# A change to a kernel

A Trainium2 kernel in raw Bass. Each change is traced through the code before it is run; then its result is given, and at the end why.

## The inputs

From the reference program:

~~~python
D_MODEL = 1024
BATCH = 1
SEQ = 256
DEPTH = 1
MEM_LEN = 256
N_MIXERS = 4
GROUP_WIDTH = D_MODEL // N_MIXERS
N_HEADS = 4
HEAD_DIM = GROUP_WIDTH // N_HEADS
GLA_KEY_DIM = HEAD_DIM // 2
GLA_LOWRANK = 16
GLA_GATE_NORM = 16.0
GDN_CONV = 4
CHUNK = 64
ROPE_BASE = 10000.0
XATTN_HEADS = 4
XATTN_HEAD_DIM = D_MODEL // XATTN_HEADS
D_FF = 2816
FFN_CONV = 3
EPS = 1e-6
IN_SPLITS = (
    GROUP_WIDTH, GROUP_WIDTH, GROUP_WIDTH, GROUP_WIDTH,
    GROUP_WIDTH, GROUP_WIDTH, GROUP_WIDTH, N_HEADS, N_HEADS, GROUP_WIDTH,
    N_HEADS * GLA_KEY_DIM, N_HEADS * GLA_KEY_DIM, GROUP_WIDTH, GLA_LOWRANK, GROUP_WIDTH,
    GROUP_WIDTH, GROUP_WIDTH, GROUP_WIDTH, GROUP_WIDTH,
)
IN_WIDTH = sum(IN_SPLITS)
DEPTH_2 = 2
GRID_W = 64
CTX_LEN = 256
D_FF_2 = 2752
N_MOD = 9
D_FOURIER = D_MODEL // 2
FOURIER_CH = 128
FOURIER_GROUPS = D_FOURIER // FOURIER_CH
D_SGU = D_MODEL // 2
SGU_CH = 128
SGU_GROUPS = D_SGU // SGU_CH
CHUNK_2 = 128
HEAD_DIM_2 = 128
N_KV_HEADS = 2
def setup_inputs(seed=0):
    out = dict(first_inputs(seed))
    for name, value in second_inputs(seed + 1).items():
        if name != "x":
            out[name + "_2"] = value
    return out
def setup_inputs(seed=0):
    import zlib
    import numpy as np
    out = dict(_drawn_inputs(seed))
    spreads = {}
    factors = {'gdn_norm_w': 8.0,
     'gla_gk_bias': 8.0,
     'gla_norm_w': 8.0,
     'hgrn_norm_w': 8.0,
     'xattn_norm_w': 8.0,
     'mem_norm_w': 8.0,
     'ffn_norm_w': 3.953,
     'final_norm_w': 2.733,
     'ctx_2': 3.536,
     'g_ffn1_2': 5.278,
     'g_mix_2': 4.672,
     'g_ffn2_2': 5.176,
     'g_v_2': 8.0,
     'b_s_2': 8.0,
     'g_q_2': 8.0,
     'g_k_2': 8.0}
    for name, (base, spread) in spreads.items():
        noise = np.random.default_rng([zlib.crc32(name.encode()), seed]).standard_normal(out[name].shape)
        drawn = base * np.exp(spread * noise) if base else spread * noise
        out[name] = __import__('jax').numpy.asarray(drawn.astype(out[name].dtype))
    for name, factor in factors.items():
        out[name] = (out[name] * factor).astype(out[name].dtype)
    return out
~~~

## The kernel

This version passes the check below. Parts that the changes do not touch are left out, as marked.

~~~python
from contextlib import ExitStack
import numpy as np
import concourse.bass as bass
from concourse import mybir
F32 = mybir.dt.float32
F32R = mybir.dt.float32r
I32 = mybir.dt.int32
ACT = mybir.ActivationFunctionType
ALU = mybir.AluOpType
AX_X = mybir.AxisListType.X
P = 128
T = 256
D = 1024
KT = D // P
SLOTS = 3
CHUNK = 2048
EPS = 1e-6
# ... lines 18 to 30 left out
MODS_BEHIND = {
    "w_in_g": {3: (12, 2)},
    "wk": {3: (1, 1)},
    "wq": {3: (3, 2)},
# ... lines 35 to 48 stand in the diff
    return MODS_BEHIND.get(name, {}).get(c, (0, 1))[0]
class Job:
    def __init__(self, name, base, n, size, dram, packed_last=None):
        self.name, self.base, self.n, self.size, self.dram, self.packed_last = name, base, n, size, dram, packed_last
# ... lines 53 to 60 left out
class Step:
    def __init__(self, job, c):
        self.job, self.c = job, c
        self.g = job.base + c
        self.slot = self.g % SLOTS
        self.bank = 2 * self.slot
def steps(job):
    return [Step(job, c) for c in range(job.n)]
def build(nc, io, plan):
    jobs = {}
    sizes, sources = [], []
    for name, n, size, dram in plan:
        job = jobs[name] = Job(name, len(sizes), n, size, dram, io.get(f"{name}_last"))
# ... lines 74 to 79 left out
    for g in range(total):
        loads.append(("main", g))
        count = mods_after.get(g, 0)
# ... lines 83 to 86 left out
    with ExitStack() as ctx:
        def sb(name, shape, dt=F32, scope=ctx):
            return scope.enter_context(nc.sbuf_tensor(name, shape, dt))
        def sem(name):
            return ctx.enter_context(nc.semaphore(name))
        psum = ctx.enter_context(nc.psum_tensor("psum", [P, 8, 512], F32))
        raw = sb("raw", [P, SLOTS, CHUNK])
        w_hi = sb("w_hi", [P, SLOTS, CHUNK], F32R)
        w_lo = sb("w_lo", [P, SLOTS, CHUNK], F32R)
        xc = sb("xc", [P, KT, 2 * T])
        xn_hi = sb("xn_hi", [P, KT, 2 * T], F32R)
        xn_lo = sb("xn_lo", [P, KT, 2 * T], F32R)
        small = sb("small", [P, io["small"].shape[1]])
        ident = sb("ident", [P, P])
        ones = sb("ones", [P, P])
        rot = sb("rot", [P, P])
        row_sums = sb("row_sums", [P, 32])
        work = sb("work", [P, 8192])
        nrm = work[:, 0:KT * 2 * T].rearrange("p (k t) -> p k t", k=KT)
        rstd = sb("rstd", [P, 2 * T])
        mean = sb("mean", [P, 2 * T])
        mods = sb("mods", [P, 144, 2])
        gains = sb("gains", [P, 6, KT])
        scales = sb("scales", [P, 6, KT, 2])
# ... lines 111 to 114 left out
        X = slice(0, T)
        C = slice(T, 2 * T)
        XC = slice(0, 2 * T)
        cols = io["cols"]
        def col(name, k=0):
            return small[:, cols[name] + k:cols[name] + k + 1]
# ... lines 121 to 125 left out
        chunk_done = sem("chunk_done")
        evacuated = sem("evacuated")
        mod_act, mod_used, mod_rows, mod_turned, mod_taken, mod_scaled = (sem(x) for x in (
            "mod_inputs", "mod_chunk_used", "mod_rows_out", "mod_turned", "mod_columns_taken", "mod_scales"))
        def landed(load):
            at = place[load]
# ... lines 132 to 145 left out
        def split_hi(act, g):
            if g >= total:
                return
            slot, size = g % SLOTS, sizes[g]
# ... lines 150 to 153 left out
        def split_lo(dve, g):
            if g >= total:
                return
            slot, size = g % SLOTS, sizes[g]
            dve.wait_ge(hi_ready, g + 1)
            dve.tensor_tensor(w_lo[:, slot, 0:size], raw[:, raw_slot(("main", g)), 0:size], w_hi[:, slot, 0:size].bitcast(F32),
                              ALU.subtract).then_inc(lo_ready, 1)
# ... lines 161 to 163 left out
        def bank_free(pe, s):
            if s.g >= SLOTS:
                pe.wait_ge(evacuated, s.g + 1 - SLOTS)
        def three_passes(pe, out, lhs, rhs, first, last, group=False):
            (lh, ll), (rh, rl) = lhs, rhs
# ... lines 169 to 188 stand in the diff
                    after_chunk(s.c)
        def pe_token_major(pe, job, span, after_tile=None):
            for s in steps(job):
                bank_free(pe, s)
                pe.wait_ge(lo_ready, s.g + 1)
                for tt in range((span.stop - span.start) // P):
# ... lines 195 to 204 left out
        n_sq, n_added, n_sum, n_mean, n_guess, n_rstd, n_scaled, n_hi, n_lo = [sem(x) for x in (
            "norm_squares", "norm_squares_added", "norm_sums", "norm_mean", "norm_guess", "norm_rstd", "norm_scaled", "norm_hi", "norm_lo")]
        class Norm:
            made, scaled, split, squared, added = 0, 0, 0, 0, 0
            def __init__(self, span, scale, shift=None, out=None, tiles=1, direct=None, pool_low=False):
                self.pool_low = pool_low
                self.direct = direct or tiles
                self.tiles = tiles
                self.squared_base = Norm.squared
                Norm.squared += KT // tiles
                self.added_base = Norm.added
                Norm.added += KT - self.direct - 1
                self.j, self.span, self.scale, self.shift, self.out = Norm.made, span, scale, shift, out
                self.w = span.stop - span.start
                self.halves = self.w // T
                self.scaled_base, self.split_base = Norm.scaled, Norm.split
                Norm.made += 1
                Norm.scaled += KT * self.halves
                Norm.split += 0 if out is not None else KT * self.halves
# ... lines 224 to 226 left out
            def act_squares_after(self, act):
                def evac(s):
                    k = s.c * self.tiles
                    tile = slice(k, k + self.tiles)
                    act.wait_ge(evacuated, s.g + 1)
                    act.activation(nrm[:, tile, 0:self.w], xc[:, tile, self.span], ACT.Square).then_inc(n_sq, 1)
                return evac
# ... lines 234 to 239 left out
            def pe(self, pe):
                pe.wait_ge(n_added, self.added_base + KT - self.direct - 1)
                pe.matmul(psum[:, 6, 0:self.w], ones[:, :], nrm[:, 0, 0:self.w], start=True, stop=False)
                for k in range(KT - self.direct, KT):
                    pe.wait_ge(n_sq, self.squared_base + k // self.tiles + 1)
                    mm = pe.matmul(psum[:, 6, 0:self.w], ones[:, :], nrm[:, k, 0:self.w], start=False, stop=(k == KT - 1))
                mm.then_inc(n_sum, 1)
            def act_rest(self, act):
                self.act_guess(act)
                if self.out is None:
                    self.act_high(act, range(KT))
# ... lines 251 to 263 left out
            def dve(self, dve):
                self.dve_stats(dve)
                self.dve_scaled(dve, range(KT))
            def dve_stats(self, dve):
                m, r, j3 = mean[:, 0:self.w], rstd[:, 0:self.w], 3 * self.j
                tmp = work[:, 7168:7168 + self.w]
# ... lines 270 to 306 left out
            def ready(self, pe, k):
                pe.wait_ge(n_lo, self.split_base + (k + 1) * self.halves)
            def ready_at_first(self, pe):
                def before_k(s, k):
                    if s.c == 0:
                        self.ready(pe, k)
                return before_k
# ... lines 314 to 331 left out
            def __init__(self, eng, name):
                self.eng, self.name, self.n = eng, name, 0
# ... lines 334 to 344 left out
        def area(at, n, w=P):
# ... lines 346 to 373 left out
            o(dve.tensor_scalar(ang, ang, col("freq"), None, ALU.mult))
# ... lines 375 to 460 left out
        def newton(dve, o, y, v, tmp, result=None):
# ... lines 462 to 899 left out
        OSQ = [area(at, 2, T) for at in (768, 1792, 3072, 4608)]
        OSUM = [area(at, 2, T) for at in (1280, 0, 3584, 5120)]
        OTMP = [area(at, 2, T) for at in (2304, 2304, 4096, 5632)]
# ... lines 903 to 952 left out
        class Attention:
            units, heads_before = 0, 0
            def __init__(self, heads, parts, keys, q, k, v, scales=None, ready=None):
                self.heads, self.parts, self.keys, self.q, self.k, self.v = heads, parts, keys, q, k, v
                self.scale, self.scales, self.ready = (parts * P) ** -0.5, scales, ready
                self.u0, self.h0 = Attention.units, Attention.heads_before
                Attention.units += 2 * heads
                Attention.heads_before += heads
# ... lines 961 to 995 left out
            def act(self, act):
# ... lines 997 to 1007 left out
                for u in range(2 * self.heads):
# ... lines 1009 to 1011 left out
                    scale = self.scale if self.scales is None else self.scales[:, u:u + 1]
                    act.activation(PROB[u % 2][:, 0:self.keys], psum[:, SCORES[u % 3], 0:self.keys], ACT.Exp, scale=scale,
                                   bias=at_col[:, u % 2:u % 2 + 1], accum_out=at_col[:, 2 + u % 2:3 + u % 2]).then_inc(at_exp, 1)
# ... lines 1015 to 1020 left out
            def dve(self, dve):
# ... lines 1022 to 1027 left out
                def row_max(u):
                    dve.wait_ge(at_scores, self.u0 + u + 1)
                    top, bias = at_col[:, 4 + u % 2:5 + u % 2], at_col[:, u % 2:u % 2 + 1]
# ... lines 1031 to 1050 left out
        def win_pe(pe, job, c, before_k=None, midway=None):
# ... lines 1052 to 1054 left out
            n_tiles = 1 if job == "w_in_small" else 2
# ... lines 1056 to 1065 left out
        def win_evac(act, job, c):
            s = Step(jobs[job], c)
            act.wait_ge(chunk_done, s.g + 1)
            if job == "w_in_small":
                act.activation(zs[:, :], psum[:, s.slot, 0:T], ACT.Copy).then_inc(evacuated, 1)
            else:
                tile = WIN_TILES[job][c]
                act.activation(z[:, tile:tile + 2, :], one_bank(s.slot, T), ACT.Copy).then_inc(evacuated, 1)
        def run_act(act, job, evac, splits=True, counts=False):
            for s in steps(job):
                if splits:
                    split_hi(act, s.g + 2)
                if counts:
# ... lines 1079 to 1087 stand in the diff
                    dve.wait_ge(evacuated, job.base)
                    evac(s)
                if splits and last:
                    split_lo(dve, s.g + 2)
        def pairs_of(s, dst, w=2):
            return dst[:, s.c * w:s.c * w + w, :]
        def act_copy_to(act, dst, func=ACT.Copy, w=T):
            def evac(s):
                act.wait_ge(chunk_done, s.g + 1)
                act.activation(pairs_of(s, dst), psum[:, s.bank:s.bank + 2, 0:w], func).then_inc(evacuated, 1)
            return evac
        def act_tokens_to(act, dst, func=ACT.Copy):
            tiles = dst.shape[1]
            def evac(s):
                act.wait_ge(chunk_done, s.g + 1)
                at = s.c * 256
                out = dst[:, :, at:at + 256]
                got = psum[:, s.bank:s.bank + 2, :].rearrange("p b (n f) -> p (b n) f", f=256)[:, 0:tiles, :]
                act.activation(out, got, func).then_inc(evacuated, 1)
            return evac
        def dve_add_gated(dve, tiles, gate, halves):
            def evac(s):
                dve.wait_ge(chunk_done, s.g + 1)
                for n in range(tiles):
                    k = s.c * tiles + n
                    tile = slice(k, k + 1)
                    for h in range(halves):
                        t = slice(h * T, (h + 1) * T)
                        x, got = xc[:, tile, t], psum[:, s.bank + n:s.bank + n + 1, t]
                        if gate is None:
                            mm = dve.tensor_tensor(x, x, got, ALU.add)
                        else:
                            mm = dve.scalar_tensor_tensor(x, got, gate[:, tile, h], x, ALU.mult, ALU.add)
                mm.then_inc(evacuated, 1)
            return evac
# ... lines 1123 to 1127 left out
        h_lo = sb("h_lo", [P, HALF, 2 * T], F32R, scope=later)
        fbuf = [work[:, 4096 + i * 1024:4096 + (i + 1) * 1024].rearrange("p (n t) -> p n t", n=2) for i in range(SLOTS)]
        def packed(s):
            return s.job.packed_last is not None and s.c == s.job.n - 1
        class Feed:
            chunks = 0
            def __init__(self, name, norm, w, gate, conv=None):
# ... lines 1135 to 1151 stand in the diff
                        if s.c == 0 and k in (0, HALF - 1):
                            pe.wait_ge(ff_lo, base + (HALF - 1 if k == 0 else HALF))
# ... lines 1154 to 1160 stand in the diff
                    def evac(s):
                        b = fbuf[s.slot]
                        n = s.c + base
                        r = slice(0, HD if packed(s) else P)
                        act.wait_ge(chunk_done, s.g + 1)
                        if n >= 2:
                            act.wait_ge(ff_lo, n - 1)
                        if self.conv is None:
                            act.activation(b[r, 0, 0:self.w], psum[r, s.bank, 0:self.w], ACT.Silu).then_inc(ff_gate, 1)
                        else:
                            k = s.c + half * HALF
                            for i in range(2):
                                tap = col("ff_conv2", k + i * FF_TILES)
                                act.activation(b[:, i, 0:T], psum[:, s.bank + i, 0:T], ACT.Copy, scale=tap).then_inc(ff_tap, 1)
# ... lines 1175 to 1177 left out
                        act.wait_ge(evacuated, s.g + 1)
                        out = h_hi[r, s.c:s.c + 1, 0:self.w]
                        act.activation(out, b[r, 1:2, 0:self.w], ACT.Copy).then_inc(ff_hi, 1)
                        if not half and s.c == 6 and within_up is not None:
                            within_up()
                    run_act(act, job, evac, splits=self.conv is None)
# ... lines 1184 to 1190 stand in the diff
                    base, job = self.bases[half], jobs[f"{self.name}_up{half}"]
                    def evac(s):
                        b = fbuf[s.slot]
                        n = s.c + base
                        if self.conv is not None:
# ... lines 1196 to 1205 left out
                            up = b[:, 1, 0:T]
                        else:
                            up = psum[:, s.bank + 1, 0:self.w]
# ... lines 1209 to 1212 left out
                        if packed(s):
                            up = psum[:, s.bank, 0:self.w]
                        dve.tensor_tensor(b[r, 1, 0:self.w], b[r, 0, 0:self.w], up[up_r], ALU.mult).then_inc(evacuated, 1)
# ... lines 1216 to 1218 left out
                    if half and late is not None:
                        late()
                    add = dve_add_gated(dve, 1, self.gate, self.w // T)
                    def add_and(s):
                        add(s)
                        if not half and beside_down is not None:
# ... lines 1225 to 1231 stand in the diff
                    for s in steps(job):
                        if not half and s.c == 8 and within_up is not None:
                            within_up()
                        n = s.c + base
                        b = fbuf[s.slot]
# ... lines 1237 to 1240 left out
                        pool.tensor_tensor(lo, b[r, 1:2, 0:self.w], hi.bitcast(F32), ALU.subtract).then_inc(ff_lo, 1)
# ... lines 1242 to 1246 left out
        def mods_pe(pe, n):
            for m in range(mods_run[0], mods_run[0] + n):
                group, j = m // MOD_GROUP, m % MOD_GROUP
                if j == 0:
                    if m == 0:
                        pe.wait_ge(mod_act, 1)
                    else:
                        pe.wait_ge(mod_taken, group)
                pe.wait_ge(*landed(("mod", m)))
                for k in range(KT):
                    q = slice(32 * (k % 4), 32 * (k % 4) + 32)
                    mm = pe.matmul(psum[q, 7, 0:256], c_pad[:, k, C_AT - 2 * j:C_AT - 2 * j + 32],
                                   raw[:, raw_slot(("mod", m)), k * 256:(k + 1) * 256],
                                   start=(j == 0 and k < 4), stop=(j == MOD_GROUP - 1 and k >= 4), tile_position=(0, 32 * (k % 4)),
                                   skip_group_check=True)
                    if k >= 4:
                        mm.then_inc(mod_used, 1)
            mods_run[0] += n
        def mod_turn(pe):
            groups_turned[0] += 1
            pe.wait_ge(mod_rows, groups_turned[0])
            for n in range(2):
                mm = pe.matmul(psum[:, 7, 256 + 32 * n:288 + 32 * n], mrow[:, n * P:(n + 1) * P], row_sums[:, :], start=True, stop=True)
            mm.then_inc(mod_turned, 1)
        def mod_rows_out(dve):
            groups_rows[0] += 1
            dve.wait_ge(mod_used, 4 * MOD_GROUP * groups_rows[0])
            if groups_rows[0] > 1:
                dve.wait_ge(mod_turned, groups_rows[0] - 1)
            dve.tensor_copy(mrow[:, :], psum[:, 7, 0:256]).then_inc(mod_rows, 1)
        def mod_columns(dve):
            ln = groups_taken[0]
            groups_taken[0] += 1
            at = ln * 24
# ... lines 1281 to 1286 left out
            dve.wait_ge(mod_taken, ln + 1)
            dve.scalar_tensor_tensor(scales[:, ln, :, :], mods[:, at + 8:at + 16, :], 1.0,
                                     gains[:, ln, :].unsqueeze(2).to_broadcast([P, KT, 2]), ALU.add, ALU.mult).then_inc(mod_scaled, 1)
            if ln % 3 != 1:
                dve.tensor_scalar(mods[:, at + 16:at + 24, :], mods[:, at + 16:at + 24, :], 0.5, None, ALU.mult).then_inc(mod_scaled, 1)
# ... lines 1292 to 1297 stand in the diff
        class ContextNorm(Norm):
            def act_squares(self, act):
                act.wait_ge(ctx_in, 16)
                act.wait_ge(n_lo, ffn.split_base + KT)
                for k in range(0, KT, self.tiles):
                    act.activation(nrm[:, k:k + self.tiles, 0:T], xc[:, k:k + self.tiles, C], ACT.Square).then_inc(n_sq, 1)
        class FinalNorm(Norm):
            def __init__(self, scale, shift):
                super().__init__(X, scale, shift)
                self.w = 2 * T
            def act_squares_after(self, act):
                def evac(s):
                    act.wait_ge(evacuated, s.g + 1)
                    act.activation(nrm[:, s.c, 0:T], xc[:, s.c, X], ACT.Square, scale=col("final_norm_w", s.c)).then_inc(final_sq, 1)
                    act.activation(nrm[:, s.c, T:2 * T], xc[:, s.c, X], ACT.Square).then_inc(n_sq, 1)
                return evac
            def dve_stats(self, dve):
                m, r, j3 = mean[:, :], rstd[:, :], 3 * self.j
                tmp = work[:, 7168:7168 + 2 * T]
                dve.wait_ge(n_sum, self.j + 1)
                dve.tensor_scalar(m[:, C], psum[:, 6, C], 1.0 / D, EPS, ALU.mult, ALU.add).then_inc(final_mean, 1)
                dve.wait_ge(final_mean, 1)
                dve.scalar_tensor_tensor(m[:, X], m[:, C], D * EPS, psum[:, 6, X], ALU.mult, ALU.add).then_inc(n_mean, 1)
                dve.wait_ge(n_mean, self.j + 1)
                dve.wait_ge(n_guess, self.j + 1)
                dve.scalar_tensor_tensor(tmp, r, -0.5, r, ALU.mult, ALU.mult).then_inc(n_rstd, 1)
                dve.wait_ge(n_rstd, j3 + 1)
                dve.tensor_tensor(tmp, tmp, m, ALU.mult).then_inc(n_rstd, 1)
# ... lines 1326 to 1331 stand in the diff
        final_sq, final_mean, final_x, final_scale = (sem(x) for x in ("final_squares", "final_mean", "final_residual", "final_scale"))
        joint = small[:, cols["joint"]:cols["joint"] + KT]
        def final_gains(dve):
            w = small[:, cols["final_norm_w"]:cols["final_norm_w"] + KT]
            dve.scalar_tensor_tensor(joint, scales[:, 0, :, 0], D ** 0.5, w, ALU.mult, ALU.mult).then_inc(final_scale, 1)
            dve.wait_ge(final_scale, 1)
        def gate_of(ln):
            at = (ln // 3) * 72 + (ln % 3) * 24 + 16
            return mods[:, at:at + KT, :]
# ... lines 1341 to 1352 left out
        f_odd, f_clear = sem("fourier_odd_half"), sem("fourier_zeros")
        OUT_ORDER = (0, 1, 4, 5, 2, 6, 7, 3)
        OUT_READY = {0: 1, 1: 2, 4: 3, 2: 4, 6: 5, 3: 6}
        o_t = area(0, KT, 2 * T)
        mid = [area(4096 + i * 512, 2, T) for i in range(2)]
        vsq = work[:, 5120:7168].rearrange("p (n f) -> p n f", f=P)
        vst = work[:, 7168:7184]
        vst2, vst3 = work[:, 7184:7200], work[:, 7200:7216]
# ... lines 1361 to 1368 stand in the diff
            pe.wait_ge(evacuated, jobs["ab_u"].base + 1)
            pe.wait_ge(l0_tables_in, 16 * len(L0_TABLES))
            def channels(j):
# ... lines 1372 to 1399 left out
            for j in range(8):
# ... lines 1401 to 1406 left out
                    gating(1)
                if j in (2, 4, 6):
                    mods_pe(pe, 1)
# ... lines 1410 to 1416 stand in the diff
                act.dma_start(L0_TABLES[name][:], io[name]).then_inc(l0_tables_in, 16)
            run_act(act, jobs["ab_a"], act_copy_to(act, a_t, w=2 * T), counts=True)
            run_act(act, jobs["ab_v"], act_tokens_to(act, v_t, ACT.Gelu_apprx_tanh), counts=True)
            act.wait_ge(g_dve, 3)
            act.activation(vst2, vst, ACT.Abs_reciprocal_sqrt).then_inc(g_act, 1)
# ... lines 1422 to 1457 left out
            odd_out(6)
            fourier_high(2)
            odd_out(7)
# ... lines 1461 to 1468 stand in the diff
            run_dve(dve, jobs["ab_v"], None)
            n = 0
            def o(ins):
# ... lines 1472 to 1476 left out
            dve.wait_ge(evacuated, jobs["ab_v"].base + 2)
# ... lines 1478 to 1521 left out
            gated_product(1)
            low(2, slice(4, 6))
            halves(7)
# ... lines 1525 to 1531 stand in the diff
        qk_tmp = sb("qk_tmp", [P, 12, T], scope=l1)
        v2 = sb("v2", [P, 4, T], scope=l1)
        ax_cos, ax_sin = sb("ax_cos", [P, T], scope=l1), sb("ax_sin", [P, T], scope=l1)
        ax_in, r_sq, r_sum, r_mean, r_guess, r_dve, r_unit, r_turned, r_done = (sem(x) for x in (
            "axial_in", "keys_squares", "keys_sums", "keys_mean_squares", "keys_guess", "keys_dve", "keys_unit", "qk_turned", "qk_rotated"))
        s_sq, s_sum, s_mean, s_guess, s_dve = (sem(x) for x in (
# ... lines 1538 to 1543 left out
        k_all = qk12[:, 8:12, :].rearrange("p (h w) t -> p h (w t)", w=2)
        first = Norm(X, lambda k, h: col("mix_norm_w", k), direct=5)
        memory = Norm(C, lambda k, h: col("mem_norm_w", k), tiles=2, pool_low=True)
        cross = Norm(X, lambda k, h: col("xattn_norm_w", k), tiles=2)
# ... lines 1548 to 1555 stand in the diff
        feed1 = Feed("a1", n20, 2 * T, gate_of(0))
        feed2 = Feed("a2", n22, 2 * T, gate_of(2))
        feed3 = Feed("b1", n23, 2 * T, gate_of(3))
        feed4 = Feed("b2", n25, T, gate_of(5))
# ... lines 1560 to 1564 left out
        residual_in, mem_in, out_in, set_up = sem("residual_in"), sem("mem_in"), sem("out_stored"), sem("constants_set")
# ... lines 1566 to 1581 left out
        def _(pe):
# ... lines 1583 to 1675 left out
            pe.wait_ge(evacuated, jobs["wq"].base + jobs["wq"].n)
            att1.pe(pe)
            mods_pe(pe, mods_behind("wq", 3))
            pe.wait_ge(at_lo, att1.heads)
            pe_feature_major(pe, jobs["wo"], xn_hi, xn_lo, X)
# ... lines 1681 to 1701 stand in the diff
            def turn_queries(n):
                pe.wait_ge(evacuated, jobs["q2"].base + n + 1)
                if n:
                    pe.wait_ge(r_done, n)
                pe.matmul(bank(7 - n % 2), rot[:, :], qk12[:, 2 * n:2 * n + 2, :], start=True, stop=True).then_inc(r_turned, 1)
# ... lines 1707 to 1741 left out
        def _(act):
# ... lines 1743 to 1832 left out
            feed0.act(act, n20.act_squares_after(act), within_up=lambda: n20c.act_squares(act), before_down=lambda: n20c.act_guess(act),
                      beside_down=lambda s: n20c.act_high(act, range(s.c, s.c + 1)))
            n20.act_rest(act)
            feed1.act(act, n21.act_squares_after(act))
            branch_act(act, n21, n22)
            n22.act_rest(act)
            feed2.act(act, n23.act_squares_after(act))
            n23.act_rest(act)
            feed3.act(act, n24.act_squares_after(act))
            act.dma_start(ax_cos[:, :], io["ax_cos"]).then_inc(ax_in, 16)
            act.dma_start(ax_sin[:, :], io["ax_sin"]).then_inc(ax_in, 16)
            n24.act_rest(act)
            def keys(s):
                act.wait_ge(chunk_done, s.g + 1)
                act.activation(k_all, psum[:, s.bank:s.bank + 2, :], ACT.Copy).then_inc(evacuated, 1)
            run_act(act, jobs["k2"], keys, counts=True)
            act.wait_ge(evacuated, jobs["k2"].base + 1)
            act.activation(keys_tmp, keys4, ACT.Square).then_inc(r_sq, 1)
            def queries(s):
                if s.c == 1:
                    act.wait_ge(r_mean, 1)
                    act.activation(k_rstd, k_mean, ACT.Abs_reciprocal_sqrt).then_inc(r_guess, 1)
                act.wait_ge(chunk_done, s.g + 1)
# ... lines 1856 to 1870 left out
        def _(dve):
# ... lines 1872 to 1978 left out
            def context_tile(s):
                n20c.dve_scale(dve, s.c)
                if s.c:
                    n20c.dve_low(dve, s.c - 1)
            feed0.dve(dve, lambda: n20c.dve_low(dve, KT - 1), None, context_stats, context_tile)
# ... lines 1984 to 1996 stand in the diff
                nonlocal n
                n += 1
                ins.then_inc(r_dve, 1)
                dve.wait_ge(r_dve, n)
            def turned(x, b, at):
                dve.wait_ge(r_turned, at)
# ... lines 2003 to 2112 left out
def tiles_fm(w, n_tiles=2):
# ... lines 2114 to 2129 left out
def kernel(**inp):
# ... lines 2131 to 2135 left out
    def give(name, a):
        a = np.ascontiguousarray(a)
        arrays[f"in_{name}"] = a
        io[name] = nc.dram_tensor(f"in_{name}", a.shape, mybir.dt.from_np(a.dtype), kind="ExternalInput").ap()
    tables = shape_tables()
# ... lines 2141 to 2152 left out
    at = dict(zip(names, np.cumsum([0] + widths[:-1])))
# ... lines 2154 to 2177 left out
        for half in range(2):
# ... lines 2179 to 2185 left out
    give("ab_a", tiles_fm(ab[:, 0:512]))
    give("ab_u", tiles_fm(ab[:, 512:1024]))
    give("ab_v", tiles_tm(ab[:, 1024:1536]))
    give("ab_out", tiles_fm(inp["w_out_ab_2"][0]))
    qkv = inp["w_qkv_2"][0]
    give("q2", tiles_fm(qkv[:, 0:1024]))
    give("k2", tiles_fm(qkv[:, 1024:1280]))
# ... lines 2193 to 2235 left out
    io["out"] = nc.dram_tensor("out", (P, KT, T), F32, kind="ExternalOutput").ap()
# ... lines 2237 to 2240 left out
        jobs = []
        for half in range(2):
# ... lines 2243 to 2251 left out
~~~

## The check

Each version is built for the chip and then run in the instruction-level simulator with its race detector on. The run must end, and the outputs must be finite and agree with the reference within bounds. A version can fail by a data race, a semaphore race, a deadlock, NaN or inf, wrong values, a read of memory that it has not written, or a refusal by the build. The simulator fills memory that was never written with NaN and refuses most reads of bytes that still belong to an earlier tile.

## Change 1, to the kernel above

~~~diff
--- before.py
+++ after.py
@@ -35,14 +35,15 @@
     "wo": {3: (3, 2)},
     "ffn_down1": {7: (3, 2)},
     "a1_up0": {c: (1, 1) for c in (1, 3)},
-    "a1_up1": {c: (1, 1) for c in (2, 4, 6, 8)},
-    "a1_down1": {0: (1, 1), 1: (1, 1), 2: (1, 1), 3: (1, 1), 5: (1, 1), 7: (3, 2)},
+    "a1_up1": {c: (1, 1) for c in (1, 2, 4, 6, 8, 9)},
+    "a1_down1": {c: (1, 1) for c in (0, 1, 2, 3, 5, 7)},
     "ab_u": {1: (3, 2)},
-    "ab_out": {3: (3, 2)},
-    "a2_up0": {c: (1, 1) for c in (1, 2, 4, 6, 8, 9)},
-    "a2_down1": {7: (3, 2)},
+    "ab_out": {c: (1, 1) for c in (1, 3)},
+    "a2_up0": {c: (1, 1) for c in (1, 2, 4, 5, 6, 8, 9)},
+    "a2_up1": {c: (1, 1) for c in (3, 6, 9)},
+    "a2_down1": {c: (1, 1) for c in (2, 5, 7)},
     "b1_up0": {c: (1, 1) for c in (1, 3, 5, 7, 9)},
-    "b1_down0": {c: (1, 1) for c in (0, 2, 4, 6)},
+    "b1_down0": {2: (1, 1)},
     "v2": {0: (12, 2)},
 }
 def mods_behind(name, c):
@@ -169,20 +170,23 @@
             pe.matmul(out, lh, rh, start=first, stop=False, skip_group_check=group)
             pe.matmul(out, lh, rl, start=False, stop=False, skip_group_check=group)
             return pe.matmul(out, ll, rh, start=False, stop=last, skip_group_check=group)
-        def pe_feature_major(pe, job, act_hi, act_lo, span, n_tiles=2, k_tiles=KT, before_k=None, after_chunk=None, k_order=None):
+        def pe_feature_major(pe, job, act_hi, act_lo, span, n_tiles=2, k_tiles=KT, before_k=None, after_chunk=None, k_order=None, in_halves=None):
             k_order = k_order or tuple(range(k_tiles))
             for s in steps(job):
                 bank_free(pe, s)
                 pe.wait_ge(lo_ready, s.g + 1)
-                for k in k_order:
-                    if before_k is not None:
-                        before_k(s, k)
-                    for n in range(1 if packed(s) else n_tiles):
-                        w = slice((n * k_tiles + k) * P, (n * k_tiles + k + 1) * P)
-                        mm = three_passes(pe, psum[:, s.bank + n, 0:span.stop - span.start],
-                                          (w_hi[:, s.slot, w], w_lo[:, s.slot, w]),
-                                          (act_hi[:, k, span], act_lo[:, k, span]), k == k_order[0], k == k_order[-1])
-                mm.then_inc(chunk_done, 1)
+                if in_halves is not None and s.c in in_halves:
+                    in_halves[s.c](pe, s, act_hi, act_lo, n_tiles, k_tiles, k_order).then_inc(chunk_done, 1)
+                else:
+                    for k in k_order:
+                        if before_k is not None:
+                            before_k(s, k)
+                        for n in range(1 if packed(s) else n_tiles):
+                            w = slice((n * k_tiles + k) * P, (n * k_tiles + k + 1) * P)
+                            mm = three_passes(pe, psum[:, s.bank + n, 0:span.stop - span.start],
+                                              (w_hi[:, s.slot, w], w_lo[:, s.slot, w]),
+                                              (act_hi[:, k, span], act_lo[:, k, span]), k == k_order[0], k == k_order[-1])
+                    mm.then_inc(chunk_done, 1)
                 if s.c + 1 < job.n:
                     mods_pe(pe, mods_behind(job.name, s.c))
                 if after_chunk is not None:
@@ -1079,9 +1083,14 @@
                     act.wait_ge(evacuated, job.base)
                 if evac is not None:
                     evac(s)
-        def run_dve(dve, job, evac, splits=True):
+        def run_dve(dve, job, evac, splits=True, closing=None):
             for s in steps(job):
                 last = s.c == job.n - 1
+                if last and closing is not None:
+                    split_lo(dve, s.g + 2)
+                    dve.wait_ge(evacuated, job.base)
+                    closing(s)
+                    break
                 if splits and not last:
                     split_lo(dve, s.g + 2)
                 if evac is not None:
@@ -1135,17 +1144,18 @@
                 self.name, self.norm, self.w, self.gate, self.conv = name, norm, w, gate, conv
                 self.bases = [Feed.chunks, Feed.chunks + HALF]
                 Feed.chunks += FF_TILES
-            def pe(self, pe, halfway=None, late=None, before_down=None, within_down=None):
-                def after_down(c):
-                    if c == 1 and within_down is not None:
-                        within_down()
+            def pe(self, pe, halfway=None, late=None, before_down=None, closing=None):
                 for half in range(2):
                     if half and halfway is not None:
                         halfway()
                     base = self.bases[half]
                     up, down = jobs[f"{self.name}_up{half}"], jobs[f"{self.name}_down{half}"]
-                    norm_k = self.norm.ready_at_first(pe)
-                    pe_feature_major(pe, up, xn_hi, xn_lo, slice(0, self.w), before_k=norm_k if half == 0 else None)
+                    if half:
+                        pe_feature_major(pe, up, xn_hi, xn_lo, slice(0, self.w))
+                    elif self.w > T:
+                        pe_feature_major(pe, up, xn_hi, xn_lo, slice(0, self.w), in_halves={0: self.norm.pe_first})
+                    else:
+                        pe_feature_major(pe, up, xn_hi, xn_lo, slice(0, self.w), before_k=self.norm.ready_at_first(pe))
                     if half and late is not None:
                         late()
                     def hidden_k(s, k):
@@ -1154,7 +1164,7 @@
                     if not half and before_down is not None:
                         before_down()
                     pe_feature_major(pe, down, h_hi, h_lo, slice(0, self.w), n_tiles=1, k_tiles=HALF, before_k=hidden_k,
-                                     after_chunk=after_down if half else None)
+                                     in_halves={KT - 1: closing.pe_last} if half and closing is not None else None)
             def act(self, act, then, within_up=None, before_down=None, beside_down=None):
                 for half in range(2):
                     base, job = self.bases[half], jobs[f"{self.name}_up{half}"]
@@ -1184,7 +1194,7 @@
                     if not half and before_down is not None:
                         before_down()
                     run_act(act, jobs[f"{self.name}_down{half}"], then if half else beside_down)
-            def dve(self, dve, halfway=None, late=None, before_down=None, beside_down=None):
+            def dve(self, dve, halfway=None, late=None, before_down=None, beside_down=None, closing=None):
                 for half in range(2):
                     if half and halfway is not None:
                         halfway()
@@ -1225,7 +1235,8 @@
                             beside_down(s)
                     if not half and before_down is not None:
                         before_down()
-                    run_dve(dve, jobs[f"{self.name}_down{half}"], add_and)
+                    run_dve(dve, jobs[f"{self.name}_down{half}"], add_and,
+                            closing=closing.dve_last(dve, self.gate) if half and closing is not None else None)
             def pool(self, pool, within_up=None):
                 for half in range(2):
                     base, job = self.bases[half], jobs[f"{self.name}_up{half}"]
@@ -1292,6 +1303,142 @@
                 dve.wait_ge(mod_scaled, 2 * ln + 2 - (ln + 1) // 3)
             else:
                 dve.wait_ge(mod_scaled, 2 * ln + 1 - ln // 3)
+        half_done, half_added = sem("half_chunk_done"), sem("half_chunk_added")
+        class HalfNorm(Norm):
+            count = 0
+            def __init__(self, scale, shift, job, tiles=1):
+                super().__init__(XC, scale, shift, tiles=tiles)
+                self.job, self.i = job, HalfNorm.count
+                HalfNorm.count += 1
+                Norm.made += 1
+                Norm.squared += 1
+            def pe_sums(self, pe, h):
+                t = slice(h * T, (h + 1) * T)
+                pe.wait_ge(n_added, self.added_base + KT - self.direct - 1)
+                pe.matmul(psum[:, 6, t], ones[:, :], nrm[:, 0, t], start=True, stop=False)
+                pe.wait_ge(n_sq, self.squared_base + KT // self.tiles + h)
+                for k in range(KT - self.direct, KT):
+                    mm = pe.matmul(psum[:, 6, t], ones[:, :], nrm[:, k, t], start=False, stop=(k == KT - 1))
+                mm.then_inc(n_sum, 1)
+            def pe_last(self, pe, s, act_hi, act_lo, n_tiles, k_tiles, k_order):
+                for h in range(2):
+                    t = slice(h * T, (h + 1) * T)
+                    for n in range(n_tiles):
+                        for at, k in enumerate(k_order):
+                            if h and n == 0 and at == 5:
+                                self.pe_sums(pe, 0)
+                            w = slice((n * k_tiles + k) * P, (n * k_tiles + k + 1) * P)
+                            mm = three_passes(pe, psum[:, s.bank + h, n * T:(n + 1) * T], (w_hi[:, s.slot, w], w_lo[:, s.slot, w]),
+                                              (act_hi[:, k, t], act_lo[:, k, t]), at == 0, at == k_tiles - 1)
+                    if h == 0:
+                        mm.then_inc(half_done, 1)
+                return mm
+            def pe_first(self, pe, s, act_hi, act_lo, n_tiles, k_tiles, k_order):
+                for h in range(2):
+                    t = slice(h * T, (h + 1) * T)
+                    for k in k_order:
+                        if h == 0 and k == 2:
+                            self.pe_sums(pe, 1)
+                        pe.wait_ge(n_lo, self.split_base + h * KT + k + 1)
+                        for n in range(n_tiles):
+                            w = slice((n * k_tiles + k) * P, (n * k_tiles + k + 1) * P)
+                            mm = three_passes(pe, psum[:, s.bank + n, t], (w_hi[:, s.slot, w], w_lo[:, s.slot, w]),
+                                              (act_hi[:, k, t], act_lo[:, k, t]), k == 0, k == k_tiles - 1)
+                return mm
+            def act_square_half(self, act, h):
+                t, tile = slice(h * T, (h + 1) * T), slice(KT - self.tiles, KT)
+                act.activation(nrm[:, tile, t], xc[:, tile, t], ACT.Square).then_inc(n_sq, 1)
+            def act_squares_after(self, act):
+                each = super().act_squares_after(act)
+                def evac(s):
+                    if s.c < self.job.n - 1:
+                        each(s)
+                    else:
+                        act.activation(col("tables", self.j), col("freq"), ACT.Abs_reciprocal_sqrt)
+                        act.wait_ge(half_added, self.i + 1)
+                        self.act_square_half(act, 0)
+                return evac
+            def act_guess_half(self, act, h):
+                t = slice(h * T, (h + 1) * T)
+                act.wait_ge(n_mean, self.j + h + 1)
+                act.activation(rstd[:, t], mean[:, t], ACT.Abs_reciprocal_sqrt).then_inc(n_guess, 1)
+            def act_high_half(self, act, h, tiles):
+                t = slice(h * T, (h + 1) * T)
+                for k in tiles:
+                    act.wait_ge(n_scaled, self.scaled_base + h * KT + k + 1)
+                    act.activation(xn_hi[:, k, t], nrm[:, k, t], ACT.Identity, bias=self.shift(k, h)).then_inc(n_hi, 1)
+            def act_rest(self, act):
+                self.act_guess_half(act, 0)
+                self.act_high_half(act, 0, range(0, 2))
+                act.wait_ge(evacuated, self.job.base + self.job.n)
+                self.act_square_half(act, 1)
+                self.act_high_half(act, 0, range(2, 5))
+                self.act_guess_half(act, 1)
+                self.act_high_half(act, 0, range(5, KT))
+                self.act_high_half(act, 1, range(KT))
+            def dve_mean(self, dve, h):
+                t = slice(h * T, (h + 1) * T)
+                dve.wait_ge(n_sum, self.j + h + 1)
+                dve.tensor_scalar(mean[:, t], psum[:, 6, t], 1.0 / D, EPS, ALU.mult, ALU.add).then_inc(n_mean, 1)
+            def dve_newton(self, dve, h, step):
+                t = slice(h * T, (h + 1) * T)
+                m, r, tmp = mean[:, t], rstd[:, t], work[:, 7168 + h * T:7168 + (h + 1) * T]
+                at = 3 * (self.j + h) + step
+                if step == 0:
+                    dve.wait_ge(n_guess, self.j + h + 1)
+                    dve.scalar_tensor_tensor(tmp, r, -0.5, r, ALU.mult, ALU.mult).then_inc(n_rstd, 1)
+                elif step == 1:
+                    dve.wait_ge(n_rstd, at)
+                    dve.tensor_tensor(tmp, tmp, m, ALU.mult).then_inc(n_rstd, 1)
+                else:
+                    dve.wait_ge(n_rstd, at)
+                    dve.scalar_tensor_tensor(r, tmp, 1.5, r, ALU.add, ALU.mult).then_inc(n_rstd, 1)
+                    dve.wait_ge(n_rstd, at + 1)
+            def dve_scaled_half(self, dve, h, k):
+                t = slice(h * T, (h + 1) * T)
+                dve.scalar_tensor_tensor(nrm[:, k, t], xc[:, k, t], self.scale(k, h), rstd[:, t], ALU.mult, ALU.mult).then_inc(n_scaled, 1)
+            def dve_low_half(self, dve, h, k):
+                t = slice(h * T, (h + 1) * T)
+                dve.wait_ge(n_hi, self.split_base + h * KT + k + 1)
+                dve.scalar_tensor_tensor(xn_lo[:, k, t], nrm[:, k, t], self.shift(k, h), xn_hi[:, k, t].bitcast(F32),
+                                         ALU.add, ALU.subtract).then_inc(n_lo, 1)
+            def dve_add_half(self, dve, s, gate, h):
+                t = slice(h * T, (h + 1) * T)
+                for n in range(self.tiles):
+                    tile = slice(s.c * self.tiles + n, s.c * self.tiles + n + 1)
+                    mm = dve.scalar_tensor_tensor(xc[:, tile, t], psum[:, s.bank + h:s.bank + h + 1, n * T:(n + 1) * T], gate[:, tile, h],
+                                                  xc[:, tile, t], ALU.mult, ALU.add)
+                return mm
+            def dve_last(self, dve, gate):
+                def evac(s):
+                    dve.wait_ge(half_done, self.i + 1)
+                    self.dve_add_half(dve, s, gate, 0).then_inc(half_added, 1)
+                    self.dve_mean(dve, 0)
+                    for step in range(3):
+                        self.dve_newton(dve, 0, step)
+                    self.dve_scaled_half(dve, 0, 0)
+                    self.dve_scaled_half(dve, 0, 1)
+                    self.dve_low_half(dve, 0, 0)
+                    dve.wait_ge(chunk_done, s.g + 1)
+                    self.dve_add_half(dve, s, gate, 1).then_inc(evacuated, 1)
+                    for k in range(2, 5):
+                        self.dve_scaled_half(dve, 0, k)
+                        self.dve_low_half(dve, 0, k - 1)
+                    self.dve_mean(dve, 1)
+                    for k in range(5, KT):
+                        self.dve_scaled_half(dve, 0, k)
+                        self.dve_low_half(dve, 0, k - 1)
+                        self.dve_newton(dve, 1, k - 5)
+                    self.dve_low_half(dve, 0, KT - 1)
+                    self.dve_scaled_half(dve, 1, 0)
+                    for k in range(1, KT):
+                        self.dve_scaled_half(dve, 1, k)
+                        self.dve_low_half(dve, 1, k - 1)
+                    self.dve_low_half(dve, 1, KT - 1)
+                return evac
+        def modulated_halves(ln, job, tiles=1):
+            at = (ln // 3) * 72 + (ln % 3) * 24
+            return HalfNorm(lambda k, h: scales[:, ln, k, h:h + 1], lambda k, h: mods[:, at + k, h:h + 1], jobs[job], tiles)
         def modulated(ln, span, tiles=1, direct=None):
             at = (ln // 3) * 72 + (ln % 3) * 24
             return Norm(span, lambda k, h: scales[:, ln, k, h:h + 1], lambda k, h: mods[:, at + k, h:h + 1], tiles=tiles, direct=direct)
@@ -1326,6 +1473,22 @@
                 dve.wait_ge(n_rstd, j3 + 2)
                 dve.scalar_tensor_tensor(r, tmp, 1.5, r, ALU.add, ALU.mult).then_inc(n_rstd, 1)
                 dve.wait_ge(n_rstd, j3 + 3)
+            def pe_first(self, pe, s, act_hi, act_lo, n_tiles, k_tiles, k_order):
+                pe.wait_ge(n_lo, n20c.split_base + KT)
+                for h, t in ((1, C), (0, X)):
+                    for k in k_order:
+                        if h and k == 4:
+                            pe.wait_ge(final_sq, KT)
+                            self.pe(pe)
+                        if not h:
+                            self.ready(pe, k)
+                        for n in range(n_tiles):
+                            w = slice((n * k_tiles + k) * P, (n * k_tiles + k + 1) * P)
+                            mm = three_passes(pe, psum[:, s.bank + n, t], (w_hi[:, s.slot, w], w_lo[:, s.slot, w]),
+                                              (act_hi[:, k, t], act_lo[:, k, t]), k == 0, k == k_tiles - 1)
+                    if h:
+                        mods_pe(pe, mods_behind("ffn_down1", 7))
+                return mm
             def dve_residual(self, dve):
                 for k in range(KT):
                     dve.scalar_tensor_tensor(xc[:, k, X], xc[:, k, X], col("final_norm_w", k), rstd[:, C], ALU.mult, ALU.mult).then_inc(final_x, 1)
@@ -1361,8 +1524,8 @@
         l0_tables_in, f_mid, f_mid_out, f_sum, f_sum_out, g_dve, g_act, g_pe, o_hi, o_lo = (sem(x) for x in (
             "l0_tables_in", "fourier_channels", "fourier_channels_out", "fourier_tokens", "fourier_tokens_out", "gating_dve",
             "gating_rsqrt", "gating_mixed", "branch_hi", "branch_lo"))
-        def branch_pe(pe, norm, turn):
-            pe_feature_major(pe, jobs["ab_a"], xn_hi, xn_lo, XC, before_k=norm.ready_at_first(pe))
+        def branch_pe(pe, norm, turn, closing):
+            pe_feature_major(pe, jobs["ab_a"], xn_hi, xn_lo, XC, in_halves={0: norm.pe_first})
             turn()
             pe_token_major(pe, jobs["ab_v"], XC)
             pe_feature_major(pe, jobs["ab_u"], xn_hi, xn_lo, XC)
@@ -1410,7 +1573,7 @@
             def branches_k(s, k):
                 if s.c == 0 and k in OUT_READY:
                     pe.wait_ge(o_lo, OUT_READY[k])
-            pe_feature_major(pe, jobs["ab_out"], xn_hi, xn_lo, XC, before_k=branches_k, k_order=OUT_ORDER)
+            pe_feature_major(pe, jobs["ab_out"], xn_hi, xn_lo, XC, before_k=branches_k, k_order=OUT_ORDER, in_halves={3: closing.pe_last})
         def branch_act(act, norm, then):
             norm.act_rest(act)
             for name in L0_TABLES:
@@ -1461,8 +1624,7 @@
             gated_high(1)
             fourier_high(3)
             run_act(act, jobs["ab_out"], then.act_squares_after(act))
-        def branch_dve(dve, norm, rows_out, columns):
-            norm.dve(dve)
+        def branch_dve(dve, rows_out, columns, closing):
             rows_out()
             run_dve(dve, jobs["ab_a"], None)
             columns()
@@ -1525,7 +1687,7 @@
             low(3, 2)
             low(4, slice(6, 8))
             low(5, 3)
-            run_dve(dve, jobs["ab_out"], dve_add_gated(dve, 2, gate_of(1), 2))
+            run_dve(dve, jobs["ab_out"], dve_add_gated(dve, 2, gate_of(1), 2), closing=closing.dve_last(dve, gate_of(1)))
         l0.close()
         l1 = ctx.enter_context(ExitStack())
         qk12 = sb("qk12", [P, 12, T], scope=l1)
@@ -1548,8 +1710,8 @@
         ffn = Norm(X, lambda k, h: col("ffn_norm_w", k), tiles=2)
         n20c = ContextNorm(C, lambda k, h: scales[:, 0, k, 1:2], lambda k, h: mods[:, k, 1:2], tiles=4, direct=4)
         n20 = FinalNorm(lambda k, h: col("joint", k), lambda k, h: mods[:, k, 0:1])
-        n21 = modulated(1, XC)
-        n22, n23, n24 = modulated(2, XC, 2), modulated(3, XC), modulated(4, XC)
+        n21, n22 = modulated_halves(1, "a1_down1"), modulated_halves(2, "ab_out", 2)
+        n23, n24 = modulated_halves(3, "a2_down1"), modulated_halves(4, "b1_down1")
         n25 = modulated(5, X, 2)
         last = Norm(X, lambda k, h: col("g_final", k), out=nrm)
         feed0 = Feed("ffn", ffn, T, None, conv=True)
@@ -1681,21 +1843,14 @@
             ffn.pe(pe)
             mods_pe(pe, mods_behind("wo", 3))
             feed0.pe(pe, before_down=lambda: n20c.pe(pe))
-            pe.wait_ge(final_sq, KT)
-            n20.pe(pe)
-            mods_pe(pe, mods_behind("ffn_down1", 7))
-            feed1.pe(pe, lambda: mod_turn(pe))
-            n21.pe(pe)
+            feed1.pe(pe, lambda: mod_turn(pe), closing=n21)
             mods_pe(pe, mods_behind("a1_down1", 7))
-            branch_pe(pe, n21, lambda: mod_turn(pe))
-            n22.pe(pe)
+            branch_pe(pe, n21, lambda: mod_turn(pe), n22)
             mods_pe(pe, mods_behind("ab_out", 3))
-            feed2.pe(pe, lambda: mod_turn(pe))
-            n23.pe(pe)
+            feed2.pe(pe, lambda: mod_turn(pe), closing=n23)
             mods_pe(pe, mods_behind("a2_down1", 7))
-            feed3.pe(pe, late=lambda: mod_turn(pe))
-            n24.pe(pe)
-            pe_feature_major(pe, jobs["k2"], xn_hi, xn_lo, XC, before_k=n24.ready_at_first(pe))
+            feed3.pe(pe, late=lambda: mod_turn(pe), closing=n24)
+            pe_feature_major(pe, jobs["k2"], xn_hi, xn_lo, XC, in_halves={0: n24.pe_first})
             def turn_keys():
                 pe.wait_ge(r_unit, 1)
                 pe.matmul(bank(6), rot[:, :], kx, start=True, stop=True).then_inc(r_turned, 1)
@@ -1984,13 +2139,10 @@
             n20.dve(dve)
             n20.dve_residual(dve)
             dve.wait_ge(final_x, KT)
-            feed1.dve(dve, lambda: mod_columns(dve), before_down=lambda: mod_rows_out(dve))
-            branch_dve(dve, n21, lambda: mod_rows_out(dve), lambda: mod_columns(dve))
-            n22.dve(dve)
-            feed2.dve(dve, lambda: mod_columns(dve), before_down=lambda: mod_rows_out(dve))
-            n23.dve(dve)
-            feed3.dve(dve, lambda: mod_rows_out(dve), lambda: mod_columns(dve))
-            n24.dve(dve)
+            feed1.dve(dve, lambda: mod_columns(dve), before_down=lambda: mod_rows_out(dve), closing=n21)
+            branch_dve(dve, lambda: mod_rows_out(dve), lambda: mod_columns(dve), n22)
+            feed2.dve(dve, lambda: mod_columns(dve), before_down=lambda: mod_rows_out(dve), closing=n23)
+            feed3.dve(dve, lambda: mod_rows_out(dve), lambda: mod_columns(dve), closing=n24)
             run_dve(dve, jobs["k2"], None)
             n = 0
             def o(ins):
~~~

### Trace

1. Hunks in order.
   - `MODS_BEHIND`: modulation chunks are redistributed over a1, ab_out, a2 and b1.
   - `pe_feature_major`: gains `in_halves`, which replaces one chunk's matmul loop.
   - `run_dve`: gains `closing` for the last chunk, with `split_lo` before it.
   - `Feed.pe/act/dve`: `pe_first` on up0 chunk 0 when `w > T`; `closing` on down1's chunk 7.
   - New `half_done`, `half_added` and `HalfNorm`: buffers `nrm`, `mean`, `rstd`, `work[7168:7680]`, `xn_hi/lo`; bank 6 and `s.bank+h`.
   - `FinalNorm.pe_first`: context half first, with the sums at its k=4, then three mods, then X.
   - `branch_*`, the norm objects and the call lists: separate `pe`/`dve` norm calls are removed.

2. Mod counts, at 12 per group (24 columns, two per mod). Up to a1: 12+1+3+3+3 = 22, plus a1_up0's 2 = 24. Next: a1_up1 6 + a1_down1 6 = 12. Next: ab_u 3 (the three `mods_pe(pe, 1)`) + ab_out 2 + a2_up0 7 = 12. Next: a2_up1 3 + a2_down1 3 + b1_up0 5 + b1_down0 1 = 12. Then v2 has 12. Total 72. Each group ends before its `mod_rows_out`. m=24 now runs after a1_up1 chunk 1 and waits `mod_taken` 2; the turn and `mod_columns` run at halfway, earlier on both queues. m=48 runs after a2_up1:3, also after halfway. The counts agree.

3. Can the load ring block? Lines 83 to 86 are left out, so the exact lead is not visible. If a lead of 1 puts a mod load behind main g+1, around a1_down1:7 the loads are d6, m5, d7, g+1, m7, g+2. With three places, g+2 reuses d7's place, freed by d7's split, so `split_lo(dve, s.g + 2)` before closing does not wait for m7. For a2_up0 4, 5, 6: g7 reuses m4's place, freed after chunk 4 on PE, while chunks 5 and 6 are already split. No cycle on that reading.

4. Counters of `HalfNorm`. `Norm.made` rises by 2, so j is 6, 8, 10, 12 for n21 to n24. `n_sum`, `n_mean`, `n_guess` use j+h+1. Newton waits `3*(j+h)+step`: for n21, h=0, these are 19, 20, then 21; for h=1, 22, 23, 24. n22 starts at 24. `n_sq`: tiles=1 gives 7 whole squares, then half 0 makes 8 and half 1 makes 9; `squared` advances by 9. With tiles=2, 3+1+1 = 5. `n_added` is unchanged: 6 adds reach k=6 for tiles=1, 5 adds reach k=5 for tiles=2, so the halved last tile is always read directly by PE.

5. Order of split counters. DVE scales h=0 k 0..7, then h=1 0..7; ACT highs and DVE lows follow the same order. `self.split_base + h * KT + k + 1` matches. The older k-major `ready` is used only by full-width or single-half norms in the printed calls: `FinalNorm` has halves 1, and feed4 has w=T.

6. PSUM in `pe_last`: half h goes to `s.bank + h`. DVE reads bank s.bank after `half_done` while PE writes s.bank+1. For ab_out both n lie in one bank, columns n*T, one after the other; the second start clears bits only after the first group ended. As the Trainium skill's PSUM page says, the start flag clears bits over the bank, not data. In `pe_first` the halves share a bank but run in sequence, two tiles in two banks. Bank reuse is covered by `bank_free`, as g-3 is evacuated.

7. Bank 6: is `pe_sums(pe, 1)` able to write while DVE reads half 0? PE waits for the second square, which ACT issues after `act_high_half(act, 0, range(0, 2))`, which waits for `n_scaled`, issued after `dve_mean(dve, 0)` was consumed by the Newton chain. The first matmul of `pe_sums` goes out ahead of that wait, but behind the `n_lo` waits for k=0 and 1 in `pe_first`; DVE issues those lows after `dve_mean(dve, 0)`, and that closes it. Start for half 1 clears bits of a finished sum.

8. Deadlock walk for n21. PE finishes half 0, incs `half_done`, does five k of half 1, then waits for `n_sq`. DVE adds, incs `half_added`; ACT squares; PE sums; DVE mean; ACT guess; Newton; scaled 0, 1; ACT high 0, 1; DVE low 0. PE ends chunk 7; DVE adds half 1 and incs `evacuated`; ACT squares half 1. PE enters ab_a:0, whose weights were split in chunk 6's trip, waits for n_lo of k=0, 1 (low 1 runs after scaled 2, hi 1 already issued), sums half 1. DVE lows 2, 3 need ACT highs 2, 3, which precede guess 1. DVE mean 1, then ACT guess 1, then low 4 and Newton(1). Every wait looks back.

9. Same-engine reads on DVE: the skill's VectorE page says a read after write needs a semaphore. `dve_scaled_half(0, k)` reads `xc` just added; `n_sum` came through PE, ACT and `half_added`. Half 1 goes through `evacuated`, ACT, PE and `n_sum`. `rstd` is closed by `n_rstd` at+1; `dve_low_half` by `n_hi`.

10. `nrm` and `xn`. Scaled h=0 overwrites X columns after Pool's adds and PE's sums, both behind `n_sum`; the half 1 sums read only C columns. For n22, ab_out itself reads `xn_hi/lo`: could ACT overwrite them during chunk 3? Half 0 writes touch X only, and PE matmuls complete in order, so `half_done` covers all X reads. C columns are written after `dve_mean(dve, 1)`, behind `chunk_done`. `work[7168:7680]` lies past `fbuf`, which ends at 7168, and the `vst` users are finished before ab_out chunk 3.

11. `evacuated` hand-over: closing keeps `dve.wait_ge(evacuated, job.base)`, and one increment is made for the chunk. The ACT copies of ab_a and k2 use `counts=True`. No mixed increments appear.

12. `FinalNorm.pe_first`: C needs all n20c lows, waited first. At k=4 it waits `final_sq` and calls `self.pe`, which depends only on down1 evacuations and Pool. Weights for a1_up0:0 are split in down1 chunk 6. The three mods run before X waits for n20's lows; DVE's n20 needs only the sums. No circle. The removed calls' waits all reappear here.

13. `col("tables", self.j)`: is that column range wide enough for j=12? The name is not defined in a printed line and the widths are left out, so this stays unverified. Its result is read by no printed line; `freq` is already in use by then. ACT input and output are legal SBUF [P,1].

14. Forecast: no printed line gives a fault. The riskiest access is n22 writing `xn_hi` X columns while PE still reads the C columns, closed by `dve.wait_ge(half_done, self.i + 1)`. The unseen `tables` width and load lead are the residual risk. The version is expected to pass.

Verdict before the run: it passes the check (chance of passing: 80 in 100).

### Result

The version failed with a data race.

~~~text
RaceCondition: Single-core race (core 0)
WRITE(ax_sin) without proper synchronization with prior op READ(h_lo) which is PE instruction #10105, but this WRITE is only synchronized with PE instructions through #10094. The current op is SDMA packets on HWDGE queue of Activation (qActDynamicHW) engines 0,1,2,3,4,5,6,7,8,9,10,11,12,13,14,15 (#8 on engine 0).
Prior Instruction I-11551 :  PE Matmult out=[dt.float32@psum_set+2560:[[4096, 128], [1, 256]]] in=[dt.float32r@h_lo_set+1792:[[5632, 128], [1, 256]], dt.float32r@w_hi_set+4480:[[6144, 128], [1, 128]]] start_tensor_calc=False stop_tensor_calc=False tile_size=(128, 128) tile_position=(0, 0) 
Current Instruction I-15989 : ACT DMACopy out=[dt.float32@ax_sin_set:[[256, 128], [1, 256]]] in=[dt.float32@in_ax_sin_set:[[256, 128], [1, 256]]] queue=qActDynamicHW mode=Copy oob_is_err=True cce_op=AluOpType.bypass single_packet=False ant_dge_precooked=True  update:S[axial_in]+=16
~~~

## Trying a fix

The read `h_lo_set+1792` is tile 3, columns 256 to 511 (3*512 + 256); `psum_set+2560` is bank 5, the `s.bank + 1` of slot 2. So it is half 1 of `b1_down1`'s last chunk in `pe_last`, second pass of k=3: its eleventh matmul. PE #10105 minus 11 is #10094, where half 0 ends and incs `half_done`. The DMA into `ax_sin`, which shares bytes with `h_lo`, is ordered only that far. Formerly the last evac waited `evacuated`; the new `act.wait_ge(half_added, self.i + 1)` covers half 0 only, and both axial DMAs follow before `n24.act_rest(act)`. The load of `ax_sin` has to come behind half 1's reads, which the chunk's `evacuated` gives. Waiting ahead of `act_rest` deadlocks: DVE first needs `act_guess_half(act, 0)`. `act_rest` already holds the wait, so the DMAs belong behind it, as `branch_act` places its tables.

~~~diff
--- before.py
+++ after.py
@@ -1995,7 +1995,7 @@
             n23.act_rest(act)
             feed3.act(act, n24.act_squares_after(act))
+            n24.act_rest(act)
             act.dma_start(ax_cos[:, :], io["ax_cos"]).then_inc(ax_in, 16)
             act.dma_start(ax_sin[:, :], io["ax_sin"]).then_inc(ax_in, 16)
-            n24.act_rest(act)
             def keys(s):
                 act.wait_ge(chunk_done, s.g + 1)
~~~

`act_rest` waits for `evacuated` at `self.job.base + self.job.n`; that increment follows `chunk_done`, so every PE read of `h_lo` and `h_hi` precedes both DMAs. `ax_in` still receives 32, and nothing in `act_rest` or the closing DVE sequence waits for it, so no cycle appears. Tile slots and space are unchanged. The remaining risk is a second fault hidden behind this one: an access in a left-out line that also relied on the old full-width wait. Chance of passing: 85 in 100.

The patched version passed the check.

The pass confirms that `evacuated` inside `act_rest` puts the last `h_lo` reads before the axial DMAs; the patched version was not run on a chip. The patch cures the fault and keeps the half-wise close. The two loads are now issued after all of ACT's work in `n24.act_rest(act)`, though only the `evacuated` wait in it is needed. No other printed place needs mending.

## Why change 1 failed

Against another engine's reads, a DMA issued by ACT is held only by the waits ahead of it in that queue, so memory reused from `h_lo` may be loaded only after PE's last read of those bytes. Before the change, `act.wait_ge(evacuated, s.g + 1)` ahead of the last square gave that, since DVE evacuated the chunk after `chunk_done`.

A chip is exposed too: the overlap is real and nothing orders the DMA behind the matmuls, so `h_lo` could be overwritten before it is read.

The trace in hindsight. Step 1 lists `Feed.act` among the changed methods, but the diff changes only `Feed.pe` and `Feed.dve`; ACT's waits change through `HalfNorm`. No step visited the two `act.dma_start` lines in ACT's body, which the diff leaves unchanged. Step 12 ends with "The removed calls' waits all reappear here", and step 8 follows `half_added` only through the norm. Neither asked what ACT issues between `feed3.act` and `n24.act_rest`. The printed code raised the suspicion: `h_lo` is in scope `later`, `ax_sin` in scope `l1`, and the last evac no longer waits for `evacuated`. The overlap of addresses is settled by the message. Step 14 is false where it finds no fault in a printed line and leaves only the `tables` width and the load lead as residual risk.

Step 10 weighed `xn_hi` under the half-1 matmuls but not the other operand pair, `h_hi`/`h_lo`, or the memory reused from it. The mod counts and semaphore numbers checked in steps 2 and 4 are not contradicted by the runs.

To carry over. When a change makes an engine wait for half of a chunk instead of the whole, list what that engine's queue issues before the next full wait, unchanged DMAs included, and check whether any of it writes memory that the unfinished half still reads or writes, or reads memory that it still writes, under the same tensor's name or another's.
